# A change to a kernel

A Trainium2 kernel in raw Bass. Each change is traced through the code before it is run; then its result is given, and at the end why.

## The inputs

From the reference program:

~~~python
D_MODEL = 1024
BATCH = 1
SEQ = 256
DEPTH = 2
CHUNK = 64
Q_BLOCK = 128
EPS = 1e-6
NEG_INF = -1e30
GM_WIDTH = 512
GM_GROUPS = 4
GM_CH = GM_WIDTH // GM_GROUPS
GM_SPAN = 128
MLA_HEADS = 4
MLA_Q_RANK = 256
MLA_KV_RANK = 128
MLA_NOPE = 128
MLA_ROPE = 64
MLA_V = 128
ROPE_THETA = 10000.0
DIFF_HEADS = 4
DIFF_HEAD = 64
DIFF_V = 2 * DIFF_HEAD
REL_BUCKETS = 32
REL_MAX_DIST = 128
N_BRANCH = 3
BRANCH_WIDTH = 512
FFN_DENSE = 2816
N_EXPERTS = 8
TOP_K = 2
FFN_EXPERT = 3584
N_DENSE = (DEPTH + 1) // 2
N_MOE = DEPTH // 2
A_COLS = 2 * GM_WIDTH
C_Q_COLS = DIFF_HEADS * 2 * DIFF_HEAD
C_K_COLS = DIFF_HEADS * 2 * DIFF_HEAD
C_V_COLS = DIFF_HEADS * DIFF_V
IN_SIZES = (A_COLS, MLA_Q_RANK, MLA_KV_RANK, MLA_ROPE, C_Q_COLS, C_K_COLS, C_V_COLS)
IN_SPLITS = tuple(int(v) for v in np.cumsum(IN_SIZES)[:-1])
IN_WIDTH = int(sum(IN_SIZES))
kernel_name = 'hybrid_gmlp_mla_diffattn_moe_encoder'
~~~

The reference program's inputs, by name, type and shape:

~~~text
x: float32 [1, 256, 1024]
g_mix: float32 [2, 1024]
w_in: float32 [2, 1024, 3008]
gm_ln_g: float32 [2, 512]
gm_ln_b: float32 [2, 512]
gm_w_s: float32 [2, 4, 128, 128]
gm_b_s: float32 [2, 4, 128]
mla_g_cq: float32 [2, 256]
mla_g_ckv: float32 [2, 128]
mla_w_uq: float32 [2, 256, 768]
mla_w_ukv: float32 [2, 128, 1024]
diff_lq1: float32 [2, 64]
diff_lk1: float32 [2, 64]
diff_lq2: float32 [2, 64]
diff_lk2: float32 [2, 64]
diff_g_sub: float32 [2, 128]
rel_bias: float32 [32, 4]
w_gate: float32 [2, 3, 1024, 1024]
b_gate: float32 [2, 3, 1024]
w_branch: float32 [2, 3, 512, 1024]
w_o: float32 [2, 1024, 1024]
g_ffn: float32 [2, 1024]
ffn_w1: float32 [1, 1024, 2816]
ffn_w3: float32 [1, 1024, 2816]
ffn_w2: float32 [1, 2816, 1024]
moe_router: float32 [1, 1024, 8]
moe_w1: float32 [1, 8, 1024, 3584]
moe_w3: float32 [1, 8, 1024, 3584]
moe_w2: float32 [1, 8, 3584, 1024]
g_final: float32 [1024]
~~~

## The kernel

This version passes the check below. Parts that the changes do not touch are left out, as marked.

~~~python
import math
from contextlib import ExitStack
import concourse.bass as bass
from concourse import mybir
F32 = mybir.dt.float32
F32R = mybir.dt.float32r
I32 = mybir.dt.int32
ALU = mybir.AluOpType
ACT = mybir.ActivationFunctionType
AX = mybir.AxisListType
P = 128
TOKENS, D, DEPTH = 256, 1024, 2
NB = TOKENS // P
KD = D // P
# ... lines 15 to 17 left out
HEADS = 4
GM = 512
QR, KVR, NOPE, ROPE, VD = 256, 128, 128, 64, 128
HD = 64
QC = NOPE + ROPE
CW = QR + KVR + ROPE
FD, FE, NE = 2816, 3584, 8
# ... lines 25 to 28 left out
SLOT = P
EXTRA = 2 * TOKENS // (SLOT + 1)
SLOTS = NE + EXTRA
# ... lines 32 to 43 stand in the diff
    return min(PAIR, FE - PAIR * p)
def pair_units(p):
    return pair_width(p) // 256
ORDER = [(p, m, q) for p, m in ((0, 0), (0, 1), (1, 0), (1, 1), (0, 2), (2, 0), (2, 1), (1, 2), (3, 0), (3, 1), (2, 2), (3, 2))
         for q in range(pair_units(p))]
UNITS = len(ORDER)
assert UNITS == 42 and pair_width(PAIRS - 1) == 512
def unit_end(p, m):
    return max(n for n, (p2, m2, _) in enumerate(ORDER) if (p2, m2) == (p, m))
TURNS = [10, 10, 19, 19, 31, 31, 37]
TAKEN = [14, 14, 23, 23, 35, 35, 40]
GATHERED = 31
HE_TAKEN = [39, 40]
GATES_TURNED = 27
HE = 2 * PAIRS - 1
RING, EHI, EHI_WORK = 14, 4, 3
EARLY = 2
HI_OF = [n % 4 if n < 36 else (n - 36) % 3 for n in range(UNITS)]
# ... lines 62 to 77 left out
T_TRI = T_ID + P
T_IOTA = T_TRI + P
T_LOW = T_IOTA + SLOT
T_THR = T_LOW + NE * NE
T_EID = T_THR + NM
# ... lines 83 to 86 left out
T_W = T_SIN + NB * ROPE // 2
MIX_UNITS = 34
G_DQ, G_DK, G_C, G_DV, G_V, G_U = range(6)
G_GATES = [6, 7, 8, 9, 10, 13]
G_BRS = [11, 12, 14, 15, 16, 17]
G_O = 18
MIX_GROUPS = 20
BR_READS = [(1, 1), (0, 1), (0, 2), (1, 2), (0, 3), (1, 3)]
RAW, HI = 4, 3
# ... lines 96 to 101 left out
    first = sum(1 if i in G_BRS else 2 for i in range(g))
# ... lines 103 to 115 left out
USES = (
# ... lines 117 to 120 left out
    at = [k for k, _ in USES].index(key)
    bank = USES[at][1]
# ... lines 123 to 125 left out
def encoder(nc, ins, out):
    ctx = ExitStack()
    with ctx:
        arena_bytes = 212480
        base = -(-nc.sbuf_base // 512) * 512
        ctx.enter_context(nc.sbuf_tensor("arena", [P, arena_bytes // 4], F32))
        def at(name, offset, shape, dtype=F32):
            size = 4
            for n in shape[1:]:
                size *= n
            assert offset + size <= arena_bytes, name
            return nc.alloc_sbuf_tensor_at(name, shape, dtype, offset=base + offset)
        place = [0]
        def keep(name, shape, dtype=F32):
            size = 4
            for n in shape[1:]:
                size *= n
            t = at(name, place[0], shape, dtype)
            place[0] += -(-size // 32) * 32
            return t
        X = keep("X", [P, NB, D])
# ... lines 147 to 155 left out
        tab = keep("tab", [P, T_W])
# ... lines 157 to 171 left out
        work = place[0]
        def w(name, offset, shape, dtype=F32):
# ... lines 174 to 190 left out
        zeros = w("zeros", o, [P, D])
# ... lines 192 to 240 left out
        E_GATES, E_MERGED = 7, 3
# ... lines 242 to 251 left out
        Gg = w("Gg", o + 9216, [P, NB, SLOT])
        GT = w("GT", o + 10240, [SLOT, NB, P])
        o += 11264
        ysb = at("ysb", over_h + 8192, [SLOT, D])
# ... lines 256 to 262 stand in the diff
        last_lo = at("last_lo", over_xn + 6144, [P, 4, SLOT], F32R)
        place[0] = work + o
        lgT = keep("lgT", [NE, TOKENS])
        lg = keep("lg", [P, NB, NE])
        pair = keep("pair", [P, NB, NE * NE])
# ... lines 268 to 278 left out
        idx = keep("idx", [P, NM])
# ... lines 280 to 282 left out
        tmp = keep("tmp", [P, EXTRA, NM])
# ... lines 284 to 295 stand in the diff
        row0 = keep("row0", [P, NE])
# ... lines 297 to 304 stand in the diff
        big = [ctx.enter_context(nc.psum_tensor(f"big{i}", [P, 2, 512], F32)) for i in range(2)]
        small = ctx.enter_context(nc.psum_tensor("small", [P, 4, 512], F32))
        def sem(name):
            return ctx.enter_context(nc.semaphore(name))
# ... lines 309 to 326 left out
        unit_done = sem("unit_done")
# ... lines 328 to 399 left out
        ehi_ready = sem("ehi_ready")
        elo_ready = sem("elo_ready")
        eunit_done = sem("eunit_done")
        g_ready = sem("g_ready")
        zero_ready = sem("zero_ready")
        zeroed = sem("zeroed")
# ... lines 406 to 408 left out
        y_out = sem("y_out")
        y_left = sem("y_left")
        light_turned = sem("light_turned")
        light_taken = sem("light_taken")
# ... lines 413 to 417 left out
        gather_done = sem("gather_done")
        he_ready = sem("he_ready")
        sil_done = sem("sil_done")
        act_done = sem("act_done")
        ahi_ready = sem("ahi_ready")
        alo_ready = sem("alo_ready")
        hid_turned = sem("hid_turned")
        hehi_ready = sem("hehi_ready")
        gt_done = sem("gt_done")
        gt_ready = sem("gt_ready")
        y_ready = sem("y_ready")
        y_first = sem("y_first")
        y_half = sem("y_half")
        spread_done = sem("spread_done")
        spread_added = sem("spread_added")
        out_done = sem("out_done")
# ... lines 434 to 440 stand in the diff
            g = next(g for g in range(MIX_GROUPS) if u in group_units(g))
            j = group_units(g).index(u)
            if g < 6:
                c0 = (DQ0, DK0, C0, DV0, V0, U0)[g]
                cols = CW if g == G_C else 512
                src = w_in[l, 512 * j:512 * j + 512, c0:c0 + cols]
# ... lines 447 to 491 left out
        def turn_bank(t):
            return 3 if t % 2 or t == HE - 1 else 2
# ... lines 494 to 497 left out
        def bc(ap, axis, shape):
            return ap.unsqueeze(axis).to_broadcast(shape)
# ... lines 500 to 547 left out
        def _(pool):
# ... lines 549 to 582 left out
            width = 2 * TOKENS - 1
            for b, (c, keys) in enumerate(((0, P), (P, TOKENS))):
                src = bass.AP(skew, TOKENS - 1 - b * P, [[skew_row - 1, P], [width, HEADS], [1, keys]])
                pool.dma_start(bmask[:, :, c:c + keys], src).then_inc(bias_in, 16)
            gate_bias(0)
# ... lines 588 to 598 stand in the diff
            middle_weights(1)
# ... lines 600 to 616 left out
            last = pool.value_load(metai[0:1, SLOTS:SLOTS + 1], min_val=NE - 1, max_val=SLOTS - 1)
            def result_waited(s):
                pool.wait_ge(marked, 2 * s - 1)
                pool.wait_ge(he_ready, 2 * s)
                pool.tensor_tensor(mark[:, :], eps[:, :], eps[:, :], ALU.add).then_inc(marked, 1)
                slot_in(s + 1)
# ... lines 623 to 638 stand in the diff
            pool.wait_ge(y_out, 16 * (last + 1))
# ... lines 640 to 659 left out
        def first_place(k):
            t = (small[:, 3, :], small[:, 2, :], small[:, 1, :], big[1][:, 0, :])[k // 2]
# ... lines 662 to 669 stand in the diff
        def _(act):
            split = [0]
            def split_to(n):
                while split[0] <= min(n, NU - 1):
                    u = split[0]
                    _, kt, cols = units[u]
                    act.wait_ge(raw_in[u % RAW], 16 * (u // RAW + 1))
# ... lines 677 to 853 left out
            def unit_hi(s, n):
                act.wait_ge(eraw_in[n % RING], 16 * (UNITS // RING * s + n // RING + 1))
                if not (isinstance(s, int) and s == 0 and n < EHI):
                    act.wait_ge(eunit_done, UNITS * s + hi_before(n))
                act.activation(ehi[HI_OF[n]][:, :], eraw[n % RING][:, :], ACT.Copy).then_inc(ehi_ready, 1)
            def gathered(s, i):
                act.wait_ge(gather_done, 2 * (s - 1) + i + 1)
                for k in range(4):
# ... lines 862 to 878 stand in the diff
                for n in range(UNITS):
                    if first and n == EHI - 1:
                        act.wait_ge(logits_done, 1)
                    if first and n == EARLY:
                        act.wait_ge(unit_done, NU)
                    if first and n == 5:
                        act.wait_ge(lmax_ready, 1)
                        for b in range(NB):
                            i = act.activation(ex[:, b, :], lg[:, b, :], ACT.Exp, bias=lmax[:, b:b + 1],
                                               scale=nrs[:, 3, b:b + 1])
                        i.then_inc(lexp_ready, 1)
                    if not first or n >= EARLY:
                        unit_hi(s, n)
                    if n == 3 and not first:
                        act.wait_ge(y_out, 16 * s)
                        outputs(s - 1)
                    for p in range(PAIRS):
# ... lines 896 to 902 stand in the diff
                        if n == TAKEN[t]:
                            if first and t == HE - 1:
                                act.wait_ge(scattered, 16 * 2 * NB)
                            turned(s, t)
                    if n == GATES_TURNED + 2 and first:
# ... lines 908 to 939 stand in the diff
            unit_hi(0, 0)
            act.activation(warm[:, 3:4], eps[:, :], ACT.Sqrt)
            def squares(b):
                for half in range(2):
                    act.wait_ge(x_ready, 8 + 2 * b + half + 1)
                    part = slice(512 * half, 512 * half + 512)
# ... lines 946 to 961 left out
            for b in range(NB):
                act.activation(xn[:, b, :], X[:, b, :], ACT.Copy, scale=nrs[:, 3, b:b + 1]).then_inc(xn_ready[b], 1)
            for k in range(KD):
                act.wait_ge(first_gather, k // 2 + 1)
                a = act.activation(hehi[:, k, :], first_place(k), ACT.Copy, scale=pcol[:, G_ROUTE + k:G_ROUTE + k + 1])
# ... lines 967 to 980 stand in the diff
                act.activation(nsd[:, 4, b:b + 1], nvar[:, 4, b:b + 1], ACT.Sqrt, scale=1.0 / D,
# ... lines 982 to 996 left out
        def _(dve):
            steps = [0]
            def own(ins):
                steps[0] += 1
                ins.then_inc(dve_step, 1)
                dve.wait_ge(dve_step, steps[0])
# ... lines 1003 to 1069 left out
            def diff_scores(l, j):
                for i in range(4 * j, 4 * j + 4):
                    bank = wait_filled(l, f"D{i}")
# ... lines 1073 to 1076 left out
                dve.wait_ge(freed[3], nth_use((l, f"D{4 * j + 3}"))[1])
                m = st[:, 10 + j, :].rearrange("p (i b) -> p i b", b=2)
# ... lines 1079 to 1085 stand in the diff
                n, half = divmod(i, 2)
                dve.wait_ge(unit_done, group_end(l, G_GATES[i]))
# ... lines 1088 to 1092 left out
            def mixer(l):
# ... lines 1094 to 1127 left out
                if l == 0:
                    dve.wait_ge(edots_ready, 1)
                    own(dve.tensor_tensor(nlam[:, :], edots[:, :, 1], edots[:, :, 0], ALU.subtract))
# ... lines 1131 to 1137 stand in the diff
                dve.wait_ge(unit_done, group_end(l, G_DV))
# ... lines 1139 to 1293 left out
                if l:
                    dve.memset(ones[:, :], 1.0)
# ... lines 1296 to 1304 stand in the diff
                    else:
                        dve.wait_ge(unit_done, group_end(l, g))
                    part = X[:, b, 512 * (g - G_O):512 * (g - G_O) + 512]
                    dve.tensor_tensor(part, part, big[g % 2][:, b, :], ALU.add).then_inc(x_ready, 1)
# ... lines 1309 to 1391 left out
            iota = tab[:, T_IOTA:T_IOTA + SLOT]
            def picked():
                for b in range(NB):
# ... lines 1395 to 1411 stand in the diff
                                                 hehi[:, 4 * i + k, :].bitcast(F32), ALU.mult, ALU.subtract)
                d.then_inc(he_ready, 1)
# ... lines 1414 to 1422 left out
            def ranked():
                dve.wait_ge(counts_read, 1)
                others = counts[:, 1:NE]
                shape = [P, RANKED, RANKED]
                less, even = (t[:, 0, 0:RANKED * RANKED].rearrange("p (e f) -> p e f", e=RANKED) for t in (pair, pair2))
                before = tab[:, T_LOW:T_LOW + NE * NE].rearrange("p (e f) -> p e f", e=NE)[:, 1:NE, 1:NE]
                dve.tensor_tensor(less, bc(others, 1, shape), bc(others, 2, shape), ALU.is_lt)
# ... lines 1430 to 1443 stand in the diff
                own(dve.tensor_tensor(mm[:, :, :], tab[:, T_TRIM:T_TRIM + NM * NM].rearrange("p (m n) -> p m n", n=NM),
                                      bc(need[:, :], 1, [P, NM, NM]), ALU.mult))
                dve.tensor_scalar(meta[:, SLOTS:SLOTS + 1], meta[:, SLOTS:SLOTS + 1], float(NE - 1), None, ALU.add)
                own(dve.tensor_reduce(idx[:, :], mm[:, :, :], AX.X, ALU.add))
                for i in range(EXTRA):
# ... lines 1449 to 1455 stand in the diff
                own(i)
                for j, part in enumerate((qm[:, :, :], gS[:, :, 0:NE])):
# ... lines 1458 to 1461 left out
                own(dve.tensor_reduce(gS[:, :, NE:SLOTS], tmp2[:, 1, :, :, :], AX.X, ALU.add))
# ... lines 1463 to 1472 stand in the diff
                own(dve.tensor_tensor(shift[:, :], shift[:, :], row0[:, :], ALU.subtract))
# ... lines 1474 to 1487 left out
            for k in range(KD):
                dve.wait_ge(first_hehi, k // 2 + 1)
                d = dve.scalar_tensor_tensor(helo[:, k, :], first_place(k), pcol[:, G_ROUTE + k:G_ROUTE + k + 1],
                                             hehi[:, k, :].bitcast(F32), ALU.mult, ALU.subtract)
# ... lines 1492 to 1498 stand in the diff
            def slot(s, first=False):
                for n in range(UNITS):
                    if not first or n >= EARLY:
                        unit_lo(s, n)
                    if n == 7 and first:
                        gate_values()
                    if n == 12 and first:
                        ranked()
                        extra_slots()
                    if n == 16 and first:
                        destinations()
                    if n == 21 and first:
                        extra_places()
                    if n == 25 and first:
                        gated()
                    for p in range(PAIRS):
                        if n == unit_end(p, 1) + 3:
                            dve.wait_ge(eunit_done, UNITS * s + unit_end(p, 1) + 1)
                            dve.wait_ge(sil_done, PAIRS * s + p + 1)
                            cols = slice(0, pair_width(p))
                            dve.tensor_tensor(hid[:, cols], hid[:, cols], flat2(big[1][0:SLOT, :, :])[:, cols],
                                              ALU.mult).then_inc(act_done, 1)
                    for t in range(HE):
# ... lines 1522 to 1538 stand in the diff
                            dve.wait_ge(eunit_done, UNITS * s + n + 1)
# ... lines 1540 to 1554 stand in the diff
                dve.tensor_tensor(nvar[:, 4, b:b + 1], nss[:, 4, 0, b:b + 1], nss[:, 4, 1, b:b + 1],
# ... lines 1556 to 1573 left out
        def _(pe):
# ... lines 1575 to 1582 left out
                def high(b):
                    for k in range(kt):
                        with_high(outs[b][:, 0:cols], ahi[:, k0 + k, b * P:b * P + P], alo[:, k0 + k, b * P:b * P + P],
                                  whi[u % HI][:, k, 0:cols], first and k == 0)
                def low(b):
                    for k in range(kt):
                        i = with_low(outs[b][:, 0:cols], ahi[:, k0 + k, b * P:b * P + P], wlo[u % RAW][:, k, 0:cols],
                                     last and k == kt - 1)
                    return i
# ... lines 1592 to 1660 left out
            def turn(o, src, n=P):
                return pe.transpose(o, src, ident[0:n, 0:n])
# ... lines 1663 to 1933 left out
            def slot(s, first=False):
                for n in range(UNITS):
                    p, m, q = ORDER[n]
                    tiles = unit_view(ehi[HI_OF[n]], n).shape[1]
                    if first and n < 4:
                        pe.wait_ge(first_he, n + 1)
                    elif not first and n in (0, 2):
                        pe.wait_ge(he_ready, 2 * (s - 1) + 1 + n // 2)
# ... lines 1942 to 1953 stand in the diff
                    xhi, xlo = (hehi, helo) if m < 2 else hidden_tiles(p)
                    first_t, last_t = (0, KD - 1) if m < 2 else (0 if p == 0 else -1, tiles * q + tiles - 1 if n == UNITS - 1 else -1)
                    def high(half, k):
                        t = tiles * q + k
                        cols = slice(512 * half, 512 * half + 512)
                        return with_high(out[0:SLOT, half, :], xhi[:, t, :], xlo[:, t, :], hi[:, k, cols], t == first_t)
                    def low(half, k):
# ... lines 1961 to 1979 stand in the diff
                    i.then_inc(eunit_done, 1)
                    if n == GATES_TURNED and first:
                        pe.wait_ge(gg_ready, 1)
                        pe.wait_ge(alo_ready, 4)
# ... lines 1984 to 1986 left out
                    for t in range(HE):
                        if n != TURNS[t]:
                            continue
                        pe.wait_ge(act_done, PAIRS * s + t // 2 + 1)
# ... lines 1991 to 2010 stand in the diff
                        pe.wait_ge(he_ready, 2 * s)
# ... lines 2012 to 2018 stand in the diff
                    raw32 = unit_view(eraw[n % RING], n)
# ... lines 2020 to 2043 stand in the diff
                    i = pe.matmul(first_place(k), X[:, b, k * P:k * P + P], Gm[:, b, :], start=b == 0, stop=b == NB - 1)
# ... lines 2045 to 2061 stand in the diff
    t = np.zeros((P, T_W), np.float32)
    i = np.arange(P)
# ... lines 2064 to 2088 left out
COLUMNS = ("g_mix", "g_ffn", "mla_g_cq", "mla_g_ckv", "diff_g_sub", "gm_b_s")
# ... lines 2090 to 2099 left out
    rows = np.concatenate([np.reshape(inputs[name], (-1, P)) for name in COLUMNS])
# ... lines 2101 to 2108 left out
~~~

## The check

Each version is built for the chip and then run in the instruction-level simulator with its race detector on. The run must end, and the outputs must be finite and agree with the reference within bounds. A version can fail by a data race, a semaphore race, a deadlock, NaN or inf, wrong values, a read of memory that it has not written, or a refusal by the build. The simulator fills memory that was never written with NaN and refuses most reads of bytes that still belong to an earlier tile. The race detector takes semaphore waits and drains, with what follows from them, as order. Queue order serves between TensorE's matmuls and transposes, except in the row-tile case below; on another engine it does not order a compute instruction's write after an earlier compute instruction's read, whatever the distance. It also counts as data races, when nothing orders them, two engines on one PSUM bank and 32-partition quadrant, reads included; two matmuls from different row tiles of one tiling mode into one bank and quadrant; and two Pool instructions in which different Q7 cores both read or both write the same 16 partitions, the cores being counted from each operand's start partition. A wait on an engine's compute instruction covers its earlier compute instructions. Most reads of SBUF or PSUM bytes last written under another tensor's name are refused, padding included.

## Change 1, to the kernel above

~~~diff
--- before.py
+++ after.py
@@ -32,12 +32,26 @@
 MORE = -(-TOKENS // SLOT) - 1
 NM = NE * MORE
 assert MORE == 1
-LIGHT, CAP = 3, 64
+PLAN = "WLWWL"
+LIGHT, CAP = PLAN.count("L") + 1, 64
 RANKED = NE - 1
+LOOP = len(PLAN)
+assert PLAN[0] == "W"
+def is_light(s):
+    return PLAN[s] == "L"
+def lights_before(s):
+    return PLAN[:s].count("L")
+def wides_before(s):
+    return s - (lights_before(s) if isinstance(s, int) else LIGHT - 1)
 def slot_row(s):
-    if isinstance(s, int) and s <= LIGHT:
-        return SLOT + CAP * (s - 1) if s else 0
-    return s * SLOT - CAP * LIGHT
+    if isinstance(s, int) and s < LOOP:
+        if is_light(s):
+            return SLOT + CAP * lights_before(s)
+        return SLOT * wides_before(s) + (CAP * (LIGHT - 1) if s else 0)
+    return s * SLOT - (SLOT - CAP) * (LIGHT - 1)
+TABLE_BLOCKS = -(-(slot_row(SLOTS) + SLOT) // SLOT)
+def rank_of_slot(s):
+    return lights_before(s) if is_light(s) else LIGHT + wides_before(s) - 1
 PAIRS = 4
 PAIR = 1024
 def pair_width(p):
@@ -256,7 +270,6 @@
         hid = at("hid", over_h + 12288, [SLOT, PAIR])
         eahi = at("eahi", over_mask, [P, 8, SLOT], F32R)
         xs = xn[:, 0, :]
-        he32 = at("he32", work + 8192 * (RAW + HI + E_GATES + E_MERGED), [P, KD, CAP])
         ea32 = at("ea32", over_mask, [P, 8, CAP])
         last32 = at("last32", over_xn + 4096, [P, 4, CAP])
         last_hi = at("last_hi", over_xn + 4096, [P, 4, SLOT], F32R)
@@ -284,12 +297,17 @@
         tmp2 = keep("tmp2", [P, 2, NB, EXTRA, NM])
         meta = keep("meta", [P, SLOTS + 1])
         metai = keep("metai", [P, SLOTS + 1], I32)
-        slot_of = keep("slot_of", [P, SLOTS])
+        place_of = keep("place_of", [P, RANKED])
+        ranks = keep("ranks", [P, RANKED, RANKED])
+        by_rank = keep("by_rank", [P, RANKED])
+        rank_row = keep("rank_row", [P, RANKED])
+        final = keep("final", [P, EXTRA + 1])
         room = keep("room", [P, NE])
         ones = keep("ones", [P, P])
         gfin = keep("gfin", [P, D])
         place[0] = -(-place[0] // 512) * 512
         ealo = keep("ealo", [P, 8, SLOT], F32R)
+        he32 = keep("he32", [P, KD, CAP])
         mark = keep("mark", [P, 1])
         counts = keep("counts", [P, NE])
         shift = keep("shift", [P, NE])
@@ -297,8 +315,7 @@
         over = keep("over", [P, NB, NE])
         placed = keep("placed", [P, NB, NE])
         mine_t = keep("mine_t", [P, 4, NB, NE])
-        is_last = keep("is_last", [P, SLOTS])
-        of_last = keep("of_last", [P, 2, NB, SLOTS])
+        of_last = keep("of_last", [P, 2, NB, RANKED])
         in_last = keep("in_last", [P, 2, NB])
         chosen = keep("chosen", [P, 4, NB])
         rowi = keep("rowi", [P, 2, NB], I32)
@@ -434,7 +451,7 @@
         skew = nc.dram_tensor("skew", [P, HEADS * (2 * TOKENS - 1)], F32, kind="Internal")
         skew_row = HEADS * (2 * TOKENS - 1)
         bias_line = nc.dram_tensor("bias_line", [HEADS, 2 * TOKENS - 1], F32, kind="Internal")
-        xs_all = nc.dram_tensor("xs_all", [(SLOTS + 1) * SLOT, D], F32, kind="Internal")
+        xs_all = nc.dram_tensor("xs_all", [slot_row(SLOTS) + SLOT, D], F32, kind="Internal")
         y_all = nc.dram_tensor("y_all", [slot_row(SLOTS), D], F32, kind="Internal")
         w_in, w_gate, w_branch, w_o = ins["w_in"], ins["w_gate"], ins["w_branch"], ins["w_o"]
         def mixer_unit(l, u):
@@ -588,11 +605,12 @@
             pool.wait_ge(x_ready, 4)
             pool.memset(zeros[:, :], 0.0).then_inc(zero_ready, 1)
             pool.wait_ge(zero_ready, 1)
-            for s in range(SLOTS + 1):
-                pool.wait_ge(unit_done, MIX_UNITS + 6 + 3 * s // 2)
-                pool.dma_start(xs_all[SLOT * s:SLOT * s + SLOT, :], zeros[:, :]).then_inc(zeroed, 16)
+            for i in range(TABLE_BLOCKS):
+                pool.wait_ge(unit_done, MIX_UNITS + 6 + 3 * i // 2)
+                r = min(SLOT * i, slot_row(SLOTS))
+                pool.dma_start(xs_all[r:r + SLOT, :], zeros[:, :]).then_inc(zeroed, 16)
             for s in range(NE - 1, SLOTS):
-                pool.wait_ge(unit_done, MIX_UNITS + 6 + 3 * (s + SLOTS + 2 - NE) // 2)
+                pool.wait_ge(unit_done, MIX_UNITS + 6 + 3 * (s + TABLE_BLOCKS + 1 - NE) // 2)
                 done = y_out if s == NE - 1 else zeroed
                 pool.dma_start(y_all[slot_row(s):slot_row(s) + SLOT, :], zeros[:, :]).then_inc(done, 16)
             pool.wait_ge(x_ready, 8)
@@ -623,16 +641,16 @@
                 pool.wait_ge(marked, 2 * s)
                 pool.wait_ge(y_ready, s)
                 pool.tensor_tensor(mark[:, :], eps[:, :], eps[:, :], ALU.add).then_inc(marked, 1)
-            for s in range(1, LIGHT + 2):
+            for s in range(1, LOOP + 1):
                 result_waited(s)
-                if s == 1:
-                    pool.dma_start(y_all[0:SLOT, :], ysb[:, :]).then_inc(y_out, 16)
+                if not is_light(s - 1):
+                    pool.dma_start(y_all[slot_row(s - 1):slot_row(s - 1) + SLOT, :], ysb[:, :]).then_inc(y_out, 16)
                     continue
                 rows = slice(slot_row(s - 1), slot_row(s - 1) + CAP)
                 pool.dma_start(y_all[rows, 0:512], ysb[0:CAP, 0:512]).then_inc(y_left, 16)
-                pool.wait_ge(y_left, 16 * (s - 1))
+                pool.wait_ge(y_left, 16 * lights_before(s))
                 pool.dma_start(y_all[rows, 512:1024], ysb[CAP:P, 0:512]).then_inc(y_out, 16)
-            with pool.Fori(LIGHT + 2, last + 1) as s:
+            with pool.Fori(LOOP + 1, last + 1) as s:
                 result_waited(s)
                 pool.dma_start(y_all[bass.ds(slot_row(s - 1), SLOT), :], ysb[:, :]).then_inc(y_out, 16)
             pool.wait_ge(marked, 2 * last + 1)
@@ -662,8 +680,6 @@
             return t[:, SLOT * (k % 2):SLOT * (k % 2) + SLOT]
         def gather_place(i, k):
             return big[i][:, 1, SLOT * k:SLOT * k + SLOT]
-        def wide(s):
-            return 0 if isinstance(s, int) and s == 0 else s - LIGHT
         def flat2(ap):
             return ap.rearrange("p a n -> p (a n)")
         @block.scalar
@@ -862,17 +878,14 @@
                     c = G_ROUTE + 4 * i + k
                     a = act.activation(hehi[:, 4 * i + k, :], gather_place(i, k), ACT.Copy, scale=pcol[:, c:c + 1])
                 a.then_inc(hehi_ready, 1)
-            def outputs(s, last_one=False):
-                if last_one:
-                    act.wait_ge(y_first, s + 1)
-                    act.activation(ysb[:, 0:512], small[0:SLOT, 0, :], ACT.Copy).then_inc(y_half, 1)
+            def outputs(s):
                 act.wait_ge(eunit_done, UNITS * s + UNITS)
-                if last_one:
-                    act.activation(ysb[:, 512:1024], small[0:SLOT, 1, :], ACT.Copy).then_inc(y_half, 1)
-                    return
-                act.activation(ysb[:, :], flat2(small[0:SLOT, 0:2, :]), ACT.Copy).then_inc(y_ready, 1)
+                if isinstance(s, int) and is_light(s):
+                    act.activation(ysb[:, 0:512], small[:, 0, :], ACT.Copy).then_inc(y_ready, 1)
+                else:
+                    act.activation(ysb[:, :], flat2(small[0:SLOT, 0:2, :]), ACT.Copy).then_inc(y_ready, 1)
             def turned(s, t):
-                act.wait_ge(hid_turned, HE * wide(s) + t + 1)
+                act.wait_ge(hid_turned, HE * wides_before(s) + t + 1)
                 hi, _ = turn_tiles(t)
                 act.activation(hi.rearrange("p a n -> p (a n)"), small[:, turn_bank(t), :], ACT.Copy).then_inc(ahi_ready, 1)
             def slot(s, first=False):
@@ -896,7 +909,7 @@
                         if n == unit_end(p, 0) + 4:
                             act.wait_ge(eunit_done, UNITS * s + unit_end(p, 0) + 1)
                             if p:
-                                act.wait_ge(hid_turned, HE * wide(s) + 2 * p)
+                                act.wait_ge(hid_turned, HE * wides_before(s) + 2 * p)
                             act.activation(hid[:, 0:pair_width(p)], flat2(big[0][0:SLOT, :, :])[:, 0:pair_width(p)],
                                            ACT.Silu).then_inc(sil_done, 1)
                     for t in range(HE):
@@ -908,32 +921,28 @@
                         act.wait_ge(gt_done, 1)
                         act.activation(GT[:, :, :].rearrange("j b t -> j (b t)"), small[0:SLOT, 2, 0:NB * P],
                                        ACT.Copy).then_inc(gt_ready, 1)
-                    if n in HE_TAKEN and not first:
+                    if n in HE_TAKEN and not (isinstance(s, int) and is_light(s + 1)):
                         act.wait_ge(eunit_done, UNITS * s + unit_end(PAIRS - 1, 1) + 1)
                         gathered(s + 1, HE_TAKEN.index(n))
-            def light_slot(s):
+            def light_slot(s, i, final=False):
                 for n in range(UNITS):
                     if n == 3:
                         act.wait_ge(y_out, 16 * s)
-                        if s == 1:
-                            outputs(0)
-                        else:
-                            act.wait_ge(eunit_done, UNITS * s)
-                            act.activation(ysb[:, 0:512], small[:, 0, :], ACT.Copy).then_inc(y_ready, 1)
+                        outputs(s - 1)
                     for p in range(PAIRS):
                         if n == unit_end(p, 0):
                             act.wait_ge(eunit_done, UNITS * s + n + 1)
                             if p:
-                                act.wait_ge(light_turned, PAIRS * (s - 1) + p)
+                                act.wait_ge(light_turned, PAIRS * i + p)
                             act.activation(hid[:, 0:light_width(p)], big[0][:, 0, 0:light_width(p)],
                                            ACT.Silu).then_inc(sil_done, 1)
                         if n == TURNS[2 * p]:
-                            act.wait_ge(light_turned, PAIRS * (s - 1) + p + 1)
+                            act.wait_ge(light_turned, PAIRS * i + p + 1)
                             tiles = light_width(p) // P
                             src = small[:, turn_bank(2 * p), 0:2 * tiles * CAP].rearrange("p (j h t) -> p j h t", j=tiles, h=2)
                             dst = light_tiles(p)[:, 0:2 * tiles, :].rearrange("p (h j) t -> p j h t", h=2)
                             act.activation(dst, src, ACT.Copy).then_inc(light_taken, 1)
-                    if n in HE_TAKEN and s == LIGHT:
+                    if n in HE_TAKEN and not final and not (s + 1 < LOOP and is_light(s + 1)):
                         act.wait_ge(eunit_done, UNITS * s + unit_end(PAIRS - 1, 1) + 1)
                         gathered(s + 1, HE_TAKEN.index(n))
             act.wait_ge(unit_done, NU - 3)
@@ -967,14 +976,24 @@
                 if k % 2:
                     a.then_inc(first_hehi, 1)
             slot(0, first=True)
-            for s in range(1, LIGHT + 1):
-                light_slot(s)
+            for s in range(1, LOOP):
+                if is_light(s):
+                    light_slot(s, lights_before(s))
+                else:
+                    slot(s)
             act.wait_ge(routed, 1)
             last = act.value_load(metai[0:1, SLOTS:SLOTS + 1], min_val=NE - 1, max_val=SLOTS - 1)
-            with act.Fori(LIGHT + 1, last + 1) as s:
+            with act.Fori(LOOP, last) as s:
                 slot(s)
+            light_slot(last, LIGHT - 1, final=True)
             act.wait_ge(early_added, 2 * NB)
-            outputs(last, last_one=True)
+            for half in range(2):
+                cols = slice(256 * half, 256 * half + 256)
+                if half:
+                    act.wait_ge(eunit_done, UNITS * last + UNITS)
+                else:
+                    act.wait_ge(y_first, 1)
+                act.activation(ysb[:, cols], small[:, 0, cols], ACT.Copy).then_inc(y_half, 1)
             act.activation(warm[:, 4:5], eps[:, :], ACT.Sqrt)
             def last_scale(b):
                 act.wait_ge(var_ready, 4 + b + 1)
@@ -1079,7 +1098,7 @@
                 negated_max(sd[:, 4 * j:4 * j + 4, :], m[:, :, 0], 0, P)
                 negated_max(sd[:, 4 * j:4 * j + 4, :], m[:, :, 1], P, TOKENS).then_inc(dmax_ready, 1)
             def unit_lo(s, n):
-                dve.wait_ge(ehi_ready, UNITS * wide(s) + n + 1)
+                dve.wait_ge(ehi_ready, UNITS * wides_before(s) + n + 1)
                 dve.tensor_tensor(elo[n % RING][:, :], eraw[n % RING][:, :],
                                   ehi[HI_OF[n]][:, :].bitcast(F32), ALU.subtract).then_inc(elo_ready, 1)
             def gate(l, i):
@@ -1131,7 +1150,7 @@
                     for i in range(DEPTH):
                         own(dve.tensor_scalar(nlam[:, i:i + 1], nlam[:, i:i + 1], -lambda_init(i), None, ALU.add))
                 if l:
-                    dve.wait_ge(zeroed, 16 * (SLOTS + 1 + SLOTS - NE))
+                    dve.wait_ge(zeroed, 16 * (TABLE_BLOCKS + SLOTS - NE))
                     dve.wait_ge(y_out, 16)
                 diff_scores(l, 0)
                 split_to(u0 + 10)
@@ -1296,9 +1315,13 @@
                     dve.memset(qS[:, :, :], -1.0)
                     dve.memset(gS[:, :, :], 0.0)
                     dve.memset(meta[:, 0:1], 0.0)
-                    dve.memset(slot_of[:, 0:1], 0.0)
+                    dve.memset(meta[:, SLOTS - 1:SLOTS], 0.0)
                     dve.memset(room[:, 0:1], float(SLOT))
-                    dve.tensor_copy(slot_of[:, NE:SLOTS], tab[:, T_IOTA + NE:T_IOTA + SLOTS])
+                    dve.memset(row0[:, 0:1], 0.0)
+                    for i in range(RANKED):
+                        at_slot = [n for n in range(1, LOOP) if rank_of_slot(n) == i]
+                        n = at_slot[0] if at_slot else NE - 1 - (RANKED - i)
+                        dve.memset(rank_row[:, i:i + 1], float(slot_row(n)))
                 def add(b, g):
                     if b == 0:
                         dve.wait_ge(first_block, 4 * l + g - G_O + 1)
@@ -1395,17 +1418,18 @@
                     i = dve.tensor_scalar(Gm[:, b, :], iota, qS[:, b, 0:1], nrs[:, 3, b:b + 1], ALU.is_equal, ALU.mult)
                 i.then_inc(g_ready, 1)
             def gated():
-                own(dve.tensor_scalar(is_last[:, :], slot_of[:, :], meta[:, SLOTS:SLOTS + 1], None, ALU.is_equal))
                 for j, part in enumerate((qS, gS)):
-                    i = dve.tensor_tensor(of_last[:, j, :, :], part[:, :, 0:SLOTS], bc(is_last[:, :], 1, [P, NB, SLOTS]), ALU.mult)
+                    i = dve.tensor_tensor(of_last[:, j, :, :], part[:, :, 1:NE], bc(ranks[:, LIGHT - 1, :], 1, [P, NB, RANKED]),
+                                          ALU.mult)
                 own(i)
                 own(dve.tensor_reduce(in_last[:, :, :], of_last[:, :, :, :], AX.X, ALU.add))
                 for b in range(NB):
-                    i = dve.tensor_scalar(Gg[:, b, :], iota, in_last[:, 0, b:b + 1], in_last[:, 1, b:b + 1],
-                                          ALU.is_equal, ALU.mult)
+                    for half in range(2):
+                        i = dve.tensor_scalar(Gg[:, b, CAP * half:CAP * half + CAP], iota[:, 0:CAP], in_last[:, 0, b:b + 1],
+                                              in_last[:, 1, b:b + 1], ALU.is_equal, ALU.mult)
                 i.then_inc(gg_ready, 1)
             def gathered(s, i):
-                dve.wait_ge(hehi_ready, 2 * (s - 1 - LIGHT) + i + 1)
+                dve.wait_ge(hehi_ready, 2 * (wides_before(s) - 1) + i + 1)
                 for k in range(4):
                     c = G_ROUTE + 4 * i + k
                     d = dve.scalar_tensor_tensor(helo[:, 4 * i + k, :], gather_place(i, k), pcol[:, c:c + 1],
@@ -1430,14 +1454,16 @@
                 own(dve.tensor_tensor(even, bc(others, 1, shape), bc(others, 2, shape), ALU.is_equal))
                 own(dve.tensor_tensor(even, even, before, ALU.mult))
                 own(dve.tensor_tensor(less, less, even, ALU.add))
-                own(dve.tensor_reduce(slot_of[:, 1:NE], less, AX.X, ALU.add))
-                own(dve.tensor_scalar(slot_of[:, 1:NE], slot_of[:, 1:NE], 1.0, None, ALU.add))
-                dve.tensor_scalar(room[:, 1:NE], slot_of[:, 1:NE], float(LIGHT), float(CAP - SLOT), ALU.is_le, ALU.mult)
-                own(dve.tensor_tensor(even, bc(slot_of[:, 1:NE], 1, shape), bc(tab[:, T_IOTA + 1:T_IOTA + NE], 2, shape),
+                own(dve.tensor_reduce(place_of[:, :], less, AX.X, ALU.add))
+                dve.tensor_scalar(room[:, 1:NE], place_of[:, :], float(LIGHT), float(CAP - SLOT), ALU.is_lt, ALU.mult)
+                own(dve.tensor_tensor(ranks[:, :, :], bc(place_of[:, :], 1, shape), bc(tab[:, T_IOTA:T_IOTA + RANKED], 2, shape),
                                       ALU.is_equal))
                 dve.tensor_scalar(room[:, 1:NE], room[:, 1:NE], float(SLOT), None, ALU.add)
-                own(dve.tensor_tensor(even, even, bc(tab[:, T_EID + 1:T_EID + NE], 1, shape), ALU.mult))
-                own(dve.tensor_reduce(meta[:, 1:NE], even, AX.X, ALU.add))
+                own(dve.tensor_tensor(even, ranks[:, :, :], bc(tab[:, T_EID + 1:T_EID + NE], 1, shape), ALU.mult))
+                own(dve.tensor_reduce(by_rank[:, :], even, AX.X, ALU.add))
+                for i in range(1, LOOP):
+                    dve.tensor_copy(meta[:, i:i + 1], by_rank[:, rank_of_slot(i):rank_of_slot(i) + 1])
+                dve.tensor_copy(meta[:, LOOP:NE - 1], by_rank[:, RANKED - (NE - 1 - LOOP):RANKED])
             def extra_slots():
                 own(dve.tensor_tensor(need[:, :], counts[:, :], room[:, :], ALU.is_gt))
                 dve.tensor_reduce(meta[:, SLOTS:SLOTS + 1], need[:, :], AX.X, ALU.add)
@@ -1449,7 +1475,12 @@
                     d = dve.scalar_tensor_tensor(pick[:, i, :], idx[:, :], float(i), need[:, :], ALU.is_equal, ALU.mult)
                 own(d)
                 own(dve.tensor_tensor(tmp[:, :, :], pick[:, :, :], bc(tab[:, T_EID:T_EID + NM], 1, [P, EXTRA, NM]), ALU.mult))
-                dve.tensor_reduce(meta[:, NE:SLOTS], tmp[:, :, :], AX.X, ALU.add)
+                own(dve.tensor_reduce(meta[:, NE - 1:SLOTS - 1], tmp[:, :, :], AX.X, ALU.add))
+                own(dve.tensor_scalar(final[:, :], tab[:, T_IOTA + NE - 1:T_IOTA + SLOTS], meta[:, SLOTS:SLOTS + 1],
+                                      by_rank[:, LIGHT - 1:LIGHT], ALU.is_equal, ALU.mult))
+                dve.tensor_tensor(meta[:, NE - 1:SLOTS], meta[:, NE - 1:SLOTS], final[:, :], ALU.add)
+                own(dve.tensor_scalar(rank_row[:, LIGHT - 1:LIGHT], meta[:, SLOTS:SLOTS + 1], float(SLOT),
+                                      float(slot_row(SLOTS) - SLOT * SLOTS), ALU.mult, ALU.add))
             def extra_places():
                 for b in range(NB):
                     i = dve.tensor_tensor(qm[:, b, :], qS[:, b, 0:NE], room[:, :], ALU.subtract)
@@ -1463,10 +1494,11 @@
                 dve.tensor_copy(metai[:, :], meta[:, :]).then_inc(routed, 1)
             def destinations():
                 places = qS[:, :, 0:NE]
-                own(dve.tensor_scalar(row0[:, :], slot_of[:, 0:NE], -1.0, float(LIGHT), ALU.add, ALU.min))
-                own(dve.tensor_scalar(row0[:, :], row0[:, :], 0.0, -float(CAP), ALU.max, ALU.mult))
-                own(dve.scalar_tensor_tensor(row0[:, :], slot_of[:, 0:NE], float(SLOT), row0[:, :], ALU.mult, ALU.add))
-                dve.tensor_scalar(shift[:, :], idx[:, :], float(SLOT), float(slot_row(NE)), ALU.mult, ALU.add)
+                shape = [P, RANKED, RANKED]
+                rows = pair[:, 0, 0:RANKED * RANKED].rearrange("p (e r) -> p e r", e=RANKED)
+                own(dve.tensor_tensor(rows, ranks[:, :, :].rearrange("p r e -> p e r"), bc(rank_row[:, :], 1, shape), ALU.mult))
+                own(dve.tensor_reduce(row0[:, 1:NE], rows, AX.X, ALU.add))
+                dve.tensor_scalar(shift[:, :], idx[:, :], float(SLOT), float(slot_row(NE - 1)), ALU.mult, ALU.add)
                 own(dve.tensor_tensor(over[:, :, :], places, bc(room[:, :], 1, [P, NB, NE]), ALU.is_ge))
                 own(dve.tensor_tensor(shift[:, :], shift[:, :], room[:, :], ALU.subtract))
                 dve.tensor_tensor(placed[:, :, :], places, bc(row0[:, :], 1, [P, NB, NE]), ALU.add)
@@ -1492,7 +1524,7 @@
                 if k % 2:
                     d.then_inc(first_he, 1)
             def turned(s, t):
-                dve.wait_ge(ahi_ready, HE * wide(s) + t + 1)
+                dve.wait_ge(ahi_ready, HE * wides_before(s) + t + 1)
                 hi, lo = turn_tiles(t)
                 dve.tensor_tensor(lo.rearrange("p a n -> p (a n)"), small[:, turn_bank(t), :],
                                   hi.rearrange("p a n -> p (a n)").bitcast(F32), ALU.subtract).then_inc(alo_ready, 1)
@@ -1522,17 +1554,24 @@
                         if n == TAKEN[t]:
                             turned(s, t)
                     if n in HE_TAKEN:
-                        if first:
+                        if isinstance(s, int) and is_light(s + 1):
                             light_gathered(s + 1, HE_TAKEN.index(n))
+                        elif isinstance(s, int):
+                            gathered(s + 1, HE_TAKEN.index(n))
                         else:
+                            light_gathered(s + 1, HE_TAKEN.index(n), SLOT)
                             gathered(s + 1, HE_TAKEN.index(n))
-            def light_gathered(s, i):
-                dve.wait_ge(gather_done, 2 * (s - 1) + i + 1)
-                dve.wait_ge(eunit_done, UNITS * (s - 1) + unit_end(PAIRS - 1, 1) + 1)
-                src = big[i][:, 1, 0:4 * CAP].rearrange("p (k t) -> p k t", k=4)
+            def light_gathered(s, i, width=CAP):
+                if width == CAP:
+                    dve.wait_ge(gather_done, 2 * (s - 1) + i + 1)
+                else:
+                    dve.wait_ge(hehi_ready, 2 * (wides_before(s) - 1) + i + 1)
+                src = big[i][:, 1, 0:4 * width].rearrange("p (k t) -> p k t", k=4)[:, :, 0:CAP]
                 gain = pcol[:, G_ROUTE + 4 * i:G_ROUTE + 4 * i + 4]
-                dve.tensor_tensor(he32[:, 4 * i:4 * i + 4, :], src, bc(gain, 2, [P, 4, CAP]), ALU.mult).then_inc(he_ready, 1)
-            def light_slot(s):
+                d = dve.tensor_tensor(he32[:, 4 * i:4 * i + 4, :], src, bc(gain, 2, [P, 4, CAP]), ALU.mult)
+                if width == CAP:
+                    d.then_inc(he_ready, 1)
+            def light_slot(s, final=False):
                 for n in range(UNITS):
                     for p in range(PAIRS):
                         if n == unit_end(p, 1):
@@ -1540,15 +1579,19 @@
                             dve.wait_ge(sil_done, PAIRS * s + p + 1)
                             cols = slice(0, light_width(p))
                             dve.tensor_tensor(hid[:, cols], hid[:, cols], big[1][:, 0, cols], ALU.mult).then_inc(act_done, 1)
-                    if n in HE_TAKEN:
-                        (gathered if s == LIGHT else light_gathered)(s + 1, HE_TAKEN.index(n))
+                    if n in HE_TAKEN and not final:
+                        to_light = s + 1 < LOOP and is_light(s + 1)
+                        if to_light:
+                            dve.wait_ge(eunit_done, UNITS * s + unit_end(PAIRS - 1, 1) + 1)
+                        (light_gathered if to_light else gathered)(s + 1, HE_TAKEN.index(n))
             slot(0, first=True)
-            for s in range(1, LIGHT + 1):
-                light_slot(s)
+            for s in range(1, LOOP):
+                (light_slot if is_light(s) else slot)(s)
             dve.wait_ge(routed, 1)
             last = dve.value_load(metai[0:1, SLOTS:SLOTS + 1], min_val=NE - 1, max_val=SLOTS - 1)
-            with dve.Fori(LIGHT + 1, last + 1) as s:
+            with dve.Fori(LOOP, last) as s:
                 slot(s)
+            light_slot(last, final=True)
             dve.wait_ge(early_added, 2 * NB)
             def last_sum(b):
                 dve.wait_ge(ss_ready, 4 + b + 1)
@@ -1942,12 +1985,12 @@
                     if m < 2 and q == 0 and p:
                         pe.wait_ge((sil_done, act_done)[m], PAIRS * s + p)
                     if m == 2:
-                        pe.wait_ge(alo_ready, HE * wide(s) + (HE if p == PAIRS - 1 else 2 * p + 1 + q // 2))
+                        pe.wait_ge(alo_ready, HE * wides_before(s) + (HE if p == PAIRS - 1 else 2 * p + 1 + q // 2))
                         if n == unit_end(0, 2) - 3 and not first:
                             pe.wait_ge(y_ready, s)
                         elif n == unit_end(0, 2) - 3:
                             pe.wait_ge(counts_read, 1)
-                    pe.wait_ge(ehi_ready, UNITS * wide(s) + n + 1)
+                    pe.wait_ge(ehi_ready, UNITS * wides_before(s) + n + 1)
                     hi, lo = unit_view(ehi[HI_OF[n]], n), unit_view(elo[n % RING], n)
                     halves = range(pair_width(p) // 512 if m < 2 else 2)
                     out = big[m] if m < 2 else small
@@ -1961,19 +2004,10 @@
                         t = tiles * q + k
                         cols = slice(512 * half, 512 * half + 512)
                         return with_low(out[0:SLOT, half, :], xhi[:, t, :], lo[:, k, cols], t == last_t)
-                    if n == UNITS - 1:
-                        for half in halves:
-                            for k in range(tiles):
-                                high(half, k)
-                            pe.wait_ge(elo_ready, UNITS * wide(s) + n + 1)
-                            for k in range(tiles):
-                                i = low(half, k)
-                            i.then_inc((y_first, eunit_done)[half], 1)
-                        continue
                     for k in range(tiles):
                         for half in halves:
                             high(half, k)
-                    pe.wait_ge(elo_ready, UNITS * wide(s) + n + 1)
+                    pe.wait_ge(elo_ready, UNITS * wides_before(s) + n + 1)
                     for k in range(tiles):
                         for half in halves:
                             i = low(half, k)
@@ -1991,20 +2025,20 @@
                         if t == 4 and first:
                             pe.wait_ge(gt_ready, 1)
                         if t == HE - 1:
-                            pe.wait_ge(alo_ready, HE * wide(s) + HE - 1)
+                            pe.wait_ge(alo_ready, HE * wides_before(s) + HE - 1)
                         for k in range(4):
                             c = 512 * (t % 2) + k * P
                             i = turn(small[:, turn_bank(t), SLOT * k:SLOT * k + SLOT], hid[:, c:c + P], SLOT)
                         i.then_inc(hid_turned, 1)
                     if n == GATHERED:
-                        gather(s + 1, CAP if first else SLOT)
+                        gather(s + 1, CAP if isinstance(s, int) and is_light(s + 1) else SLOT)
             def gather(s, rows):
                 pe.wait_ge(xs_in, 16 * s)
                 for j in range(2):
                     for k in range(4):
                         i = turn(big[j][:, 1, rows * k:rows * k + rows], xs[0:rows, (4 * j + k) * P:(4 * j + k + 1) * P], rows)
                     i.then_inc(gather_done, 1)
-            def light_slot(s):
+            def light_slot(s, i, final=False):
                 for n in range(UNITS):
                     p, m, q = ORDER[n]
                     if n == 0:
@@ -2012,7 +2046,7 @@
                     if m < 2 and q == 0 and p:
                         pe.wait_ge((sil_done, act_done)[m], PAIRS * s + p)
                     if m == 2:
-                        pe.wait_ge(light_taken, PAIRS * (s - 1) + p + 1)
+                        pe.wait_ge(light_taken, PAIRS * i + p + 1)
                         if p == 0 and q == 0:
                             pe.wait_ge(y_ready, s)
                     pe.wait_ge(eraw_in[n % RING], 16 * (UNITS // RING * s + n // RING + 1))
@@ -2020,24 +2054,31 @@
                     tiles = raw32.shape[1]
                     cols = light_width(p) if m < 2 else 512
                     out, x32 = (big[m][:, 0, :], he32) if m < 2 else (small[:, 0, :], light_tiles(p))
-                    for k in range(tiles):
+                    def products(k, c, n_cols, stop=False):
                         t = tiles * q + k
                         start = t == 0 and (m < 2 or p == 0)
-                        stop = t == KD - 1 if m < 2 else n == UNITS - 1 and k == tiles - 1
                         for side in range(2):
-                            i = pe.matmul(out[CAP * side:CAP * side + CAP, 0:cols], x32[:, t, :],
-                                          raw32[:, k, cols * side:cols * side + cols], start=start, stop=stop)
-                        if n == UNITS - 1 and k == 0:
-                            i.then_inc(y_first, 1)
-                    i.then_inc(eunit_done, 1)
+                            o = out[CAP * side:CAP * side + CAP, c:c + n_cols]
+                            d = pe.matmul(o, x32[:, t, :], raw32[:, k, cols * side + c:cols * side + c + n_cols], start=start,
+                                          stop=t == KD - 1 if m < 2 else stop)
+                        return d
+                    if final and n == UNITS - 1:
+                        for c in (0, 256):
+                            for k in range(tiles):
+                                d = products(k, c, 256, c > 0 and k == tiles - 1)
+                            d.then_inc(eunit_done if c else y_first, 1)
+                        continue
+                    for k in range(tiles):
+                        d = products(k, 0, cols, n == UNITS - 1 and k == tiles - 1)
+                    d.then_inc(eunit_done, 1)
                     for p in range(PAIRS):
                         if n == TURNS[2 * p]:
                             pe.wait_ge(act_done, PAIRS * s + p + 1)
                             for j in range(light_width(p) // P):
-                                i = turn(small[:, turn_bank(2 * p), P * j:P * j + P], hid[:, P * j:P * j + P])
-                            i.then_inc(light_turned, 1)
-                    if n == GATHERED:
-                        gather(s + 1, CAP if s < LIGHT else SLOT)
+                                d = turn(small[:, turn_bank(2 * p), P * j:P * j + P], hid[:, P * j:P * j + P])
+                            d.then_inc(light_turned, 1)
+                    if n == GATHERED and not final:
+                        gather(s + 1, CAP if s + 1 < LOOP and is_light(s + 1) else SLOT)
             pe.wait_ge(g_ready, 1)
             for k in range(KD):
                 for b in range(NB):
@@ -2045,17 +2086,21 @@
                 if k % 2:
                     i.then_inc(first_gather, 1)
             slot(0, first=True)
-            for s in range(1, LIGHT + 1):
-                light_slot(s)
+            for s in range(1, LOOP):
+                if is_light(s):
+                    light_slot(s, lights_before(s))
+                else:
+                    slot(s)
             pe.wait_ge(routed, 1)
             last = pe.value_load(metai[0:1, SLOTS:SLOTS + 1], min_val=NE - 1, max_val=SLOTS - 1)
-            with pe.Fori(LIGHT + 1, last + 1) as s:
+            with pe.Fori(LOOP, last) as s:
                 slot(s)
-            pe.wait_ge(he_ready, 2 * last + 2)
+            light_slot(last, LIGHT - 1, final=True)
             for b in range(NB):
+                pe.wait_ge(y_half, 2)
                 for half in range(2):
-                    pe.wait_ge(y_half, half + 1)
-                    pe.matmul(big[half][:, b, :], GT[:, b, :], ysb[:, 512 * half:512 * half + 512],
+                    rows = slice(CAP * half, CAP * half + CAP)
+                    pe.matmul(big[half][:, b, :], GT[rows, b, :], ysb[rows, 0:512],
                               start=True, stop=True).then_inc(spread_done, 1)
 def constants():
     import numpy as np
~~~

### Trace

1. Hunks in order.
- Plan helpers: `PLAN="WLWWL"`, so LIGHT=3 and LOOP=5; new `slot_row`, `wides_before`, `rank_of_slot`.
- `he32` gets its own arena space. `place_of`, `ranks`, `by_rank`, `rank_row` and `final` are added; `slot_of` and `is_last` go.
- `xs_all` shrinks, and the zero fill is recounted.
- Pool stores run to LOOP, then a Fori from LOOP+1.
- ACT: `outputs`, `turned`, `light_slot(s, i, final)`, slot order, and a final copy of `small[:, 0, cols]` in two 256-column parts.
- DVE: `gated`, `ranked`, `extra_slots`, `destinations`, `light_gathered(width)`, final light slot.
- PE: the last unit of a wide slot is no longer split by half; the final light unit is split by columns 0 and 256; spreading reads `GT[rows]`.

2. Rows. EXTRA=512//129=3 and SLOTS=11. `slot_row`: slot 0→0, 1→128, 4→128+64=192, 2→128·1+128=256, 3→384, 5→512, 7→768, 11→1280. The blocks tile without overlap. `xs_all` has 1408 rows and TABLE_BLOCKS=11, with the last fill at row 1280. The y zero fill covers 768 to 1280, and slots 0..6 always store the rows below 768. The DVE wait `16 * (TABLE_BLOCKS + SLOTS - NE)` is 11+3 fills, matching 11 plus three of the four y fills.

3. Experts to slots. `ranks[r,e]` is one where `place_of[e]==r`. Slots 1, 2, 3, 4 take ranks 0, 3, 4, 1; `meta[:, 5:7]` takes `by_rank[5:7]`; rank 2 goes to `last` through `final` (iota 7..10, four wide, as allocated). `rank_row[2]` = 128·last − 128 = `slot_row(last)`. `meta[:, 10]` has a memset before the add, and `meta[:, 7:10]` gets the reduce under `own`. Each new name is written before it is read, and the unowned copies into `meta` are covered by the next `own`.

4. Space. `he32` adds 2048 bytes and the small names a few hundred. The total depends on left-out allocations and cannot be formed.

5. Wide counts. `wides_before` for slots 2, 3 and 5 gives 1, 2, 3, and for a register s−2. ACT's `gathered` runs for slots 2, 3, 5 and on, so DVE's `2 * (wides_before(s) - 1) + i + 1` gives 1, 3, 5 at i=0: each meets its own increment. The `hid_turned`, `ahi_ready`, `ehi_ready` and `elo_ready` bases follow the same count. Light indices 0, 1, 2 for slots 1, 4 and last agree with four `light_turned` and four `light_taken` per light slot.

6. Does `light_gathered` without its `eunit_done` wait let `he32` be overwritten early? In slot 3 it waits on `gather_done` ≥ 7+i, incremented by PE after all of slot 1's reads of `he32`. A wait on an engine's compute instruction covers its earlier compute instructions, so that closes. In the Fori it waits on `hehi_ready`, which ACT raises after reading `big[i][:, 1]`; ACT and DVE therefore do not meet in that bank. The following `gathered` raises `he_ready`, and the final light slot's wait of 2·last covers the `he32` write.

7. First register trip, s=5: `outputs(s - 1)` takes the wide branch though slot 4 was light. It copies `small[:, 0]`, which is right, plus `small[:, 1]`, finite data left by slot 3. Pool's python trip s=5 sees `is_light(4)` and stores only columns 0:512 of `ysb`. The stale half is never stored, so this is harmless. The `y_left` waits are 16 and 32 for slots 1 and 4, matching one transfer each.

8. Results count. `y_out` starts with one fill. At slot s, `16 * s` means slots 0..s−2 are stored. The Fori trips 6..last store slots 5..last−1, and the final wait 16·(last+1) is exact. last is at least 7, so ACT, DVE and PE run slots 5 and 6 at least before the final light slot.

9. The final light unit on PE. For `final and n == UNITS - 1`:
`for c in (0, 256): for k in range(tiles): d = products(k, c, 256, ...)`
then `d.then_inc(eunit_done if c else y_first, 1)`.
`out` is `small[:, 0, :]`, and `o = out[CAP * side:CAP * side + CAP, c:c + n_cols]`. Both column parts lie in bank 0 of `small`, on partitions 0–63 and 64–127, so on all four quadrants. `y_first` rises at the last matmul of c=0; the c=256 matmuls follow at once on the PE queue with no wait in between.

10. The reader. ACT has `act.wait_ge(early_added, 2 * NB)`, then at half=0 `act.wait_ge(y_first, 1)` and `act.activation(ysb[:, cols], small[:, 0, cols], ...)` with cols 0:256. Is this read ordered against PE's c=256 writes? `y_first` covers c=0 only; the `eunit_done` wait comes at half=1, after the read. PE waits on `y_half` only after all its final matmuls. So ACT reads bank 0, all quadrants, while PE writes columns 256:512 of that bank. The Trainium skill's PSUM page says that two engines on one bank and quadrant collide even at disjoint columns, and that guarding has to be by bank and quadrant. The replaced code split across `small[.., 0, :]` and `small[.., 1, :]`, two banks; the new split is within one.

11. Could `early_added` order it? Its increments are in left-out lines. The printed chain that leads to the end of the stored slots is Pool's `y_out` for slots up to last−1, whose results ACT copies at n=3 of the final slot; nothing printed there depends on PE's unit 41. The count of `y_first` is one in this version (the earlier light and wide increments are removed), so the wait can pass as soon as c=0 ends.

12. Spread. `GT[rows]` with rows 0:64 and 64:128 uses two row tiles, but they write `big[0][:, b]` and `big[1][:, b]`, different banks. `Gg` repeats the places in both 64-column halves, so `GT` has them on both partition halves. That is consistent.

13. Weighing. Slot plan, ranks, counts and `he32` reuse hold on the printed lines, and the space total is unknown. The one fault found is the final copy: an ACT read of `small` bank 0 against PE writes to the same bank and quadrants, unordered on every schedule. The values would be right, since the columns are disjoint, so the forecast is that the race detector stops it first with a PSUM bank conflict.

Verdict before the run: it fails with a data race (chance of passing: 5 in 100).

### Result

The version failed with a data race.

~~~text
PsumBankConflict: PSUM bank conflict (core 0): Activation READ(small) and the earlier PE WRITE(small) both use PSUM bank 4, partitions 0-31, and nothing orders them: the earlier instruction is PE instruction #6887 and engine Activation is only synchronized with PE instructions through #6884.
Prior Instruction I-12096 :  PE Matmult out=[dt.float32@small_set+256:[[2048, 64], [1, 256]]] in=[dt.float32@eraw13_155_set+1280:[[2048, 128], [1, 256]], dt.float32@last32_179_set+192:[[256, 128], [1, 64]]] start_tensor_calc=False stop_tensor_calc=True tile_size=(128, 64) tile_position=(0, 0) 
Current Instruction I-2660 : ACT Activation wait:S[y_first]>=1 out=[dt.float32@ysb_175_set:[[1024, 128], [1, 256]]] in=[dt.float32@small_set:[[2048, 128], [1, 256]], 0, 1, 0] func=ActivationFunctionType.Copy  update:S[y_half]++1
~~~

## Trying a fix

Step 10 found this. Bank 4 is `small[:, 0, :]`; PE #6887, at +256 and partition 0, is the last c=256 matmul of side 0, while `y_first` orders Activation through #6884 only. Giving the column parts separate banks in the final slot keeps the early copy.

~~~diff
--- before.py
+++ after.py
@@ -994,5 +994,5 @@
                 else:
                     act.wait_ge(y_first, 1)
-                act.activation(ysb[:, cols], small[:, 0, cols], ACT.Copy).then_inc(y_half, 1)
+                act.activation(ysb[:, cols], small[:, half, 0:256], ACT.Copy).then_inc(y_half, 1)
             act.activation(warm[:, 4:5], eps[:, :], ACT.Sqrt)
             def last_scale(b):
@@ -2060,15 +2060,18 @@
                         for side in range(2):
                             o = out[CAP * side:CAP * side + CAP, c:c + n_cols]
+                            if final and m == 2:
+                                o = small[CAP * side:CAP * side + CAP, c // 256, 0:n_cols]
                             d = pe.matmul(o, x32[:, t, :], raw32[:, k, cols * side + c:cols * side + c + n_cols], start=start,
                                           stop=t == KD - 1 if m < 2 else stop)
                         return d
-                    if final and n == UNITS - 1:
+                    if final and m == 2:
                         for c in (0, 256):
                             for k in range(tiles):
-                                d = products(k, c, 256, c > 0 and k == tiles - 1)
-                            d.then_inc(eunit_done if c else y_first, 1)
-                        continue
-                    for k in range(tiles):
-                        d = products(k, 0, cols, n == UNITS - 1 and k == tiles - 1)
+                                d = products(k, c, 256, n == UNITS - 1 and k == tiles - 1)
+                            if n == UNITS - 1 and c == 0:
+                                d.then_inc(y_first, 1)
+                    else:
+                        for k in range(tiles):
+                            d = products(k, 0, cols, n == UNITS - 1 and k == tiles - 1)
                     d.then_inc(eunit_done, 1)
                     for p in range(PAIRS):
~~~

After `y_first`, PE writes only bank 1 while ACT reads bank 0; `eunit_done` then guards bank 1. Both banks start at p=0, t=0, behind the `y_ready` wait that covers the previous wide slot's copy. Each final unit still raises `eunit_done` once, and turns are still reached. No SBUF is added. What remains is a fault in the spread or the left-out tail that this stop hid, which weighs moderately. Chance of passing: 80 in 100.

The patched version passed the check.

The pass confirms that the message's conflict is gone and that the build takes the patched version, which was not run on a chip. The patch cures the fault without adding a wait: `y_first` still releases the first part early. It gives up no part of the change, but the final slot now uses a second bank of `small` and issues every `m == 2` product as two 256-column parts.

## Why change 1 failed

The deciding rule is in the stated check and the Trainium skill's PSUM page: a PE write and an ACT read of one bank and quadrant that nothing orders conflict even at disjoint columns. Before the change the same early read was safe, because `y_first` ended `small[.., 0, :]` while PE went on in `small[.., 1, :]`, another bank.

On a chip (not run) accesses that overlap would harm the run: the page measured an error and wrong data in the reader.

The trace in hindsight. Step 10 decided it, and steps 9 and 11 supplied the bank, the partitions and the single increment. Recounted, steps 2, 3, 5 and 8 hold: 1408 rows, 11 blocks, `wides_before` 1, 2, 3, and 16·(last+1).

Step 13 is false for a chip in "The values would be right, since the columns are disjoint": the PSUM page says that colliding reads mostly return wrong data, disjoint columns included.

Steps 4 and 11 rested partly on left-out lines. The message settles that `early_added` does not give the missing order, and the build accepted the space. The patched version keeps the plan, `he32` and the spread by `GT[rows, b, :]`, and its pass settles those doubts for the check.

To carry over. When part of a PSUM bank is read early, as in a split over columns of one bank, check that every matmul into the bank and quadrants read is ordered before or after the read, whichever columns it writes.
